# A change to a kernel

A Trainium2 kernel in Tile. Each change is traced through the code before it is run; then its result is given, and at the end why.

## The inputs

From the reference program:

~~~python
D_MODEL = 1024
BATCH = 1
SEQ = 1024
DEPTH = 1
D_MIX = D_MODEL
D_RWKV = D_MIX // 2
D_CONV = D_MIX - D_RWKV
HEAD_DIM = 64
N_RWKV_HEADS = D_RWKV // HEAD_DIM
N_CONV_GROUPS = D_CONV // HEAD_DIM
W_LORA = 32
A_LORA = 32
V_LORA = 32
G_LORA = 96
CONV_WIDTH = 31
FFN_CONV_WIDTH = 3
D_FF = 2816
GLU_COLS = 2 * D_CONV
RWKV_COLS = 3 * D_RWKV + W_LORA + A_LORA + G_LORA
COLS_FIRST = GLU_COLS + RWKV_COLS
COLS_REST = COLS_FIRST + V_LORA
RMS_EPS = 1e-6
LN_EPS = 1e-5
GN_EPS = 64e-5
kernel_name = "rwkv7_conformer_hymba_convffn_trunk"
_drawn_inputs = setup_inputs
def setup_inputs(seed: int = 0) -> dict:
    key = jax.random.key(seed)
    ks = iter(jax.random.split(key, 40))
    f32 = jnp.float32
    def nrm(shape, scale):
        return jax.random.normal(next(ks), shape, f32) * scale
    def unif(shape, lo, hi):
        return jax.random.uniform(next(ks), shape, f32, lo, hi)
    L, Lr = DEPTH, DEPTH - 1
    return {
        "x": nrm((BATCH, SEQ, D_MODEL), 1.0),
        "w_in_first": nrm((D_MODEL, COLS_FIRST), D_MODEL ** -0.5),
        "mu_first": unif((RWKV_COLS,), 0.0, 1.0),
        "w_in_rest": nrm((Lr, D_MODEL, COLS_REST), D_MODEL ** -0.5),
        "mu_rest": unif((Lr, RWKV_COLS + V_LORA), 0.0, 1.0),
        "vres_v0": nrm((Lr, D_RWKV), 0.5),
        "vres_up": nrm((Lr, V_LORA, D_RWKV), 0.1),
        "decay_w0": unif((L, D_RWKV), -6.0, 1.0),
        "decay_up": nrm((L, W_LORA, D_RWKV), 0.1),
        "iclr_a0": nrm((L, D_RWKV), 0.5),
        "iclr_up": nrm((L, A_LORA, D_RWKV), 0.1),
        "gate_up": nrm((L, G_LORA, D_RWKV), G_LORA ** -0.5),
        "k_k": 0.85 + nrm((L, D_RWKV), 0.05),
        "k_a": 1.0 + nrm((L, D_RWKV), 0.05),
        "r_k": nrm((L, N_RWKV_HEADS, HEAD_DIM), 0.1),
        "lnx_g": 1.0 + nrm((L, D_RWKV), 0.05),
        "lnx_b": nrm((L, D_RWKV), 0.01),
        "cconv_w": nrm((L, CONV_WIDTH, D_CONV), CONV_WIDTH ** -0.5),
        "cconv_b": nrm((L, D_CONV), 0.01),
        "cln_g": 1.0 + nrm((L, D_CONV), 0.05),
        "cln_b": nrm((L, D_CONV), 0.01),
        "w_out": nrm((L, D_MIX, D_MODEL), D_MIX ** -0.5),
        "norm_pre_mix": 1.0 + nrm((L, D_MODEL), 0.05),
        "norm_post_mix": 1.0 + nrm((L, D_MODEL), 0.05),
        "norm_pre_ffn": 1.0 + nrm((L, D_MODEL), 0.05),
        "norm_post_ffn": 1.0 + nrm((L, D_MODEL), 0.05),
        "ffn_up": nrm((L, D_MODEL, 2 * D_FF), D_MODEL ** -0.5),
        "ffn_conv_w": nrm((L, FFN_CONV_WIDTH, 2 * D_FF), FFN_CONV_WIDTH ** -0.5),
        "ffn_conv_b": nrm((L, 2 * D_FF), 0.01),
        "ffn_down": nrm((L, D_FF, D_MODEL), D_FF ** -0.5),
    }
def setup_inputs(seed=0):
    import zlib
    import numpy as np
    out = dict(_drawn_inputs(seed))
    spreads = {}
    factors = {'decay_up': 3.732, 'lnx_b': 8.0, 'cconv_b': 4.803, 'cln_b': 8.0, 'ffn_conv_b': 7.022}
    for name, (base, spread) in spreads.items():
        noise = np.random.default_rng([zlib.crc32(name.encode()), seed]).standard_normal(out[name].shape)
        drawn = base * np.exp(spread * noise) if base else spread * noise
        out[name] = __import__('jax').numpy.asarray(drawn.astype(out[name].dtype))
    for name, factor in factors.items():
        out[name] = (out[name] * factor).astype(out[name].dtype)
    return out
~~~

## The kernel

This version passes the check below. Parts that the changes do not touch are left out, as marked.

~~~python
import math
from contextlib import ExitStack, contextmanager
from itertools import islice
from types import SimpleNamespace
import numpy as np
import concourse.bacc as bacc
import concourse.bass as bass
import concourse.mybir as mybir
import concourse.tile as tile
from concourse.bass_utils import run_bass_kernel_spmd
F32 = mybir.dt.float32
F32R = mybir.dt.float32r
BF16 = mybir.dt.bfloat16
AF = mybir.ActivationFunctionType
ALU = mybir.AluOpType
AX = mybir.AxisListType
PSUM = bass.MemoryType.PSUM
DRAM = bass.MemoryType.DRAM
P = 128
SEQ = 1024
D = 1024
KT = D // P
HALF = 512
QUARTER = 256
CH = 64
NCH = QUARTER // CH
NH = 8
D_RWKV = 512
D_CONV = 512
W_LORA = 32
A_LORA = 32
G_LORA = 96
CONV_W = 31
D_FF = 2816
FT = D_FF // P
GLU = 2 * D_CONV
RMS_EPS = 1e-6
LN_EPS = 1e-5
GN_EPS = 64e-5
DECAY = math.exp(-0.5)
BUFS = {"v": 2, "gd": 1, "pt": 4, "kk": 1, "l8": 5, "ca": 6, "ck": 6, "r": 2,
        "bvg": 2, "mixr": 1, "co": 6, "c": 4, "t2": 2, "ct": 1}
EARLY, EVERY = 8, 3
PRIO = {"top": 500, "rwkv": 1000, "norm": 200000, "conv": 300000, "proj": 400000}
PARAMS = [
    ("mu_r", 4), ("mu_k", 4), ("mu_v", 4), ("mu_wa", 1), ("mu_g", 1),
    ("k_k", 4), ("k_a", 4), ("r_k", 4), ("lnx_g", 4), ("lnx_b", 4),
    ("w0", 4), ("a0", 4), ("cb", 4), ("cln_g", 4), ("cln_b", 4),
    ("pre_mix", 8), ("pre_ffn", 8), ("cw", 4 * CONV_W),
    ("fw", 3 * 2 * FT), ("fb", 2 * FT),
]
POFF = {}
_o = 0
for _n, _c in PARAMS:
    POFF[_n] = _o
    _o += _c
NPAR = _o
CONSTS = [("ident", 128), ("blk", 128), ("mask", 65), ("scan", 256)]
COFF = {}
_o = 0
for _n, _c in CONSTS:
    COFF[_n] = (_o, _o + _c)
    _o += _c
NCONST = _o
def constants():
    c = np.zeros((P, NCONST), np.float32)
    def put(name, v):
        c[:, COFF[name][0]:COFF[name][1]] = v
    i = np.arange(P)
    put("ident", np.eye(P))
    put("blk", (i[:, None] // 64) == (i[None, :] // 64))
    put("mask", (i[:, None] % CH) <= np.arange(-1, CH)[None, :])
    put("scan", (np.arange(QUARTER) % CH != 0)[None, :])
    return c
class Trunk:
    def __init__(self, ctx, tc, a):
        self.ctx, self.tc, self.nc, self.a = ctx, tc, tc.nc, a
        self.at = dict(PRIO)
        self.n = 0
    def nm(self, s):
        self.n += 1
        return f"{s}_{self.n}"
    @contextmanager
    def stream(self, name):
        old, self.tc.cur_priority = self.tc.cur_priority, self.at[name]
        yield
        self.at[name], self.tc.cur_priority = self.tc.cur_priority, old
    def bank(self, tag="pb"):
        return self.psum.tile([P, 512], F32, tag=tag, bufs=self.banks[tag], name=self.nm(tag))
    def tl(self, tag, shape, dt=F32):
        return self.mix.tile(shape, dt, tag=tag, bufs=BUFS[tag], name=self.nm(tag))
    def par(self, name, j, n=P):
        c = POFF[name] + j
        return self.params[:n, c:c + 1]
    def con(self, name):
        return self.const[:, COFF[name][0]:COFF[name][1]]
    def mm(self, out, lhsT, rhs, start=True, stop=True, skip=False):
        return self.nc.tensor.matmul(out, lhsT, rhs, start=start, stop=stop, skip_group_check=skip)
    def after(self, i, first):
        self.tc.add_manual_dep(
            i.ins, first.ins.name,
            mybir.DependencyInfo(mybir.DependencyClass.NoSync, mybir.DependencyReason.DATA),
            reason="the bank's first matmul clears it")
    def transpose(self, out, in_, n=P):
        self.nc.tensor.transpose(out, in_, self.con("ident")[:n, :n])
    def rstd(self, out, ssum, scale, eps, tag="var"):
        n = out.shape[1]
        v = self.small.tile([P, 8], F32, tag=tag, bufs=2, name=self.nm("var"))
        self.nc.vector.tensor_scalar(v[:, :n], ssum, scale, eps, ALU.mult, ALU.add)
        self.nc.gpsimd.tensor_tensor(out, v[:, :n], self.mhalf[:, :n], ALU.pow)
    def split(self, hi, lo, src, pool=False):
        eng = self.nc.gpsimd if pool else self.nc.vector
        return self.nc.scalar.copy(hi, src), eng.tensor_tensor(lo, src, hi.bitcast(F32), ALU.subtract)
    def weight(self, src, shape, held=False):
        with self.tc.high_priority():
            raw = self.wp.tile(shape, F32, tag="wr", bufs=3, name=self.nm("wr"))
            self.nc.sync.dma_start(raw, src)
            if held:
                hi, lo = (self.hp.tile(shape, F32R, tag="h", name=self.nm("w")) for _ in range(2))
            else:
                hi, lo = (self.wp.tile(shape, F32R, tag=t, bufs=2, name=self.nm(t)) for t in ("wh", "wl"))
            self.split(hi, lo, raw, True)
        return hi, lo
    def setup(self):
        nc, tc, ctx, a = self.nc, self.tc, self.ctx, self.a
        pool = lambda name, **kw: ctx.enter_context(tc.tile_pool(name=name, bufs=1, **kw))
        self.cp = pool("const")
        self.small = ctx.enter_context(tc.tile_pool(name="small", bufs=4))
        self.wp = ctx.enter_context(tc.tile_pool(name="wp", bufs=1))
        self.hp = ctx.enter_context(tc.tile_pool(name="hp", bufs=2 * KT))
        self.dp = pool("dram", space=DRAM)
        self.rowp = pool("rowp")
        cp = self.cp
        self.params = cp.tile([P, NPAR], F32, name="params")
        self.const = cp.tile([P, NCONST], F32, name="const")
        with tc.high_priority():
            nc.sync.dma_start(self.const[:, :P], a["consts"][:, :P])
        nc.sync.dma_start(self.params, a["params"])
        nc.sync.dma_start(self.const[:, P:], a["consts"][:, P:])
        self.mhalf = cp.tile([P, 8], F32, name="mhalf")
        nc.gpsimd.memset(self.mhalf, -0.5)
        self.mixd = self.dp.tile([SEQ, D], F32, name="mixd")
        self.x1d = self.dp.tile([SEQ, D], F32, name="x1d")
        self.ssq = cp.tile([P, 8, 4], F32, name="ssq")
        self.ecarry = cp.tile([P, 2, EARLY, 2], F32, name="ecarry")
    def setup_mixer(self, ctx):
        nc, tc, a = self.nc, self.tc, self.a
        pool = lambda name, bufs=1: ctx.enter_context(tc.tile_pool(name=name, bufs=bufs))
        cp = pool("mconst")
        self.mix = pool("mix")
        self.psum = ctx.enter_context(tc.tile_pool(name="psum", bufs=1, space=PSUM))
        self.banks = {"pb": 2, "pn": 1, "pe": 2}
        self.xs = [self.psum.tile([P, 512], F32, name=f"xs{g}") for g in range(2)]
        self.dw = cp.tile([P, 1024], F32, name="dw")
        self.Y = self.psum.tile([P, 512], F32, name="Y")
        self.lora = cp.tile([P, 2, D_RWKV], F32, name="lora")
        nc.sync.dma_start(self.lora, a["lora"])
        n = POFF["k_k"]
        self.omu = cp.tile([P, n], F32, name="omu")
        nc.vector.tensor_scalar(self.omu, self.params[:, :n], -1.0, 1.0, ALU.mult, ALU.add)
        ka = POFF["k_a"]
        self.hw0 = cp.tile([P, 8], F32, name="hw0")
        nc.vector.tensor_scalar(self.hw0, self.params[:, POFF["w0"]:POFF["w0"] + 8], 0.5, None, ALU.mult)
        self.ka = cp.tile([P, 8], F32, name="ka")
        ka = self.params[:, POFF["k_a"]:POFF["k_a"] + 4]
        nc.vector.tensor_scalar(self.ka[:, 0:4], ka, 0.5, None, ALU.mult)
        nc.vector.tensor_scalar(self.ka[:, 4:8], ka, -0.5, 1.0, ALU.mult, ALU.add)
        cw = self.params[:, POFF["cw"]:POFF["cw"] + 4 * CONV_W]
        nc.vector.tensor_scalar(cw, cw, 0.5, None, ALU.mult)
        self.carry = cp.tile([P, n], F32, name="carry")
        self.ccarry = cp.tile([P, 4, CONV_W - 1], F32, name="ccarry")
    def channels(self, rows, gname, hs, toks, tags=("pn",)):
        nc = self.nc
        n = len(rows) * P
        per = 512 // n
        for b, k0 in enumerate(range(0, KT, per)):
            ps = self.bank(tags[b % len(tags)])
            for i in range(per):
                k = k0 + i
                for t, row in enumerate(rows):
                    o = (k % 4) * P
                    self.transpose(ps[:, i * n + t * P:i * n + (t + 1) * P], row[k // 4][:, o:o + P])
            for i in range(per):
                g = self.par(gname, k0 + i)
                hi, lo = hs[k0 + i]
                pv = ps[:, i * n:(i + 1) * n]
                self.mark_hi = nc.scalar.activation(hi[:, toks], pv, AF.Copy, scale=g)
                self.mark_lo = nc.vector.scalar_tensor_tensor(lo[:, toks], pv, g, hi[:, toks].bitcast(F32), ALU.mult, ALU.subtract)
    def pairs(self, what):
        return [tuple(self.hp.tile([P, HALF], F32R, tag="h", name=self.nm(what)) for _ in range(2))
                for _ in range(KT)]
    def load_rows(self, h, rows):
        for t, row in enumerate(rows):
            rs = slice(h * HALF + t * P, h * HALF + (t + 1) * P)
            for j in range(2):
                self.nc.sync.dma_start(row[j], self.a["x"][rs, j * 512:(j + 1) * 512])
    def norm_rows(self, rows):
        nc = self.nc
        for t, row in enumerate(rows):
            ss = self.small.tile([P, 4], F32, tag="ss", name=self.nm("ss"))
            if t % 2:
                bs = self.small.tile([P, 4, 6], F32, tag="gn", bufs=3, name=self.nm("bs"))[:, 0:2]
                for j in range(2):
                    nc.vector.bn_stats(bs[:, j], row[j])
                nc.vector.bn_aggr(ss[:, 0:2], bs)
                nc.vector.scalar_tensor_tensor(ss[:, 2:3], ss[:, 0:1], ss[:, 0:1], ss[:, 1:2], ALU.mult, ALU.add)
            else:
                for j in range(2):
                    junk = self.tl("pt", [P, 512])
                    nc.scalar.activation(junk, row[j], AF.Square, accum_out=ss[:, j:j + 1])
                nc.vector.tensor_tensor(ss[:, 2:3], ss[:, 0:1], ss[:, 1:2], ALU.add)
            self.rstd(ss[:, 3:4], ss[:, 2:3], 1.0 if t % 2 else 1.0 / D, RMS_EPS)
            nc.scalar.activation(row[0], row[0], AF.Copy, scale=ss[:, 3:4])
            nc.vector.tensor_scalar(row[1], row[1], ss[:, 3:4], None, ALU.mult)
    def project(self, src, m, hs):
        ps = self.bank()
        for j in range(2):
            wh, wl = self.weight(src[j], [P, 4, m])
            for kk in range(4):
                hi, lo = hs[4 * j + kk]
                first, last = j == 0 and kk == 0, j == 1 and kk == 3
                self.mm(ps[:m], wh[:, kk], hi, start=first, stop=False)
                self.mm(ps[:m], wh[:, kk], lo, start=False, stop=False)
                self.mm(ps[:m], wl[:, kk], hi, start=False, stop=last)
        return ps
    def shift(self, ps, out, mu, h, n=P):
        nc = self.nc
        m = self.params[:n, mu:mu + 1]
        with self.tc.high_priority():
            nc.scalar.activation(out, ps[:n], AF.Copy, scale=self.omu[:n, mu:mu + 1])
            if h == 1:
                nc.vector.scalar_tensor_tensor(
                    out[:, 0:1], self.carry[:n, mu:mu + 1], m, out[:, 0:1], ALU.mult, ALU.add)
            else:
                nc.vector.tensor_copy(self.carry[:n, mu:mu + 1], ps[:n, HALF - 1:HALF])
            nc.vector.scalar_tensor_tensor(
                out[:, 1:], ps[:n, :HALF - 1], m, out[:, 1:], ALU.mult, ALU.add)
    def wa_in(self, h, hs, st):
        nc = self.nc
        ps = self.project(self.a["w_wa"], 64, hs)
        wa = self.dw[0:64, 0:HALF]
        self.shift(ps, wa, POFF["mu_wa"], h, 64)
        nc.scalar.activation(wa[:W_LORA], wa[:W_LORA], AF.Tanh)
        st["wa"] = wa
    def gate_in(self, h, hs, st):
        nc = self.nc
        ps = self.project(self.a["w_g"], G_LORA, hs)
        g = self.tl("gd", [G_LORA, HALF])
        self.shift(ps, g, POFF["mu_g"], h, G_LORA)
        nc.scalar.activation(g, g, AF.Tanh, scale=0.5)
        nc.vector.tensor_scalar(g, g, 0.5, 0.5, ALU.mult, ALU.add)
        st["g"] = g
    def rkv_in(self, h, hs, st, name):
        name, pp = name
        j = "rkv".index(name)
        if name == "v":
            t = self.tl("v", [P, 2, HALF])
        else:
            t = self.row("row", 4).rearrange("p (l t) -> p l t", l=2)
        for l in range(2):
            i = 4 * j + 2 * pp + l
            self.shift(self.project(self.a["w_in"][i], P, hs), t[:, l], POFF["mu_r"] + i, h)
        st[name, pp] = t
    def glu_in(self, h, hs, st, i):
        nc, a = self.nc, self.a
        ps2 = self.project(a["w_in"][16 + i], P, hs)
        c = self.tl("c", [P, CONV_W - 1 + HALF])
        with self.tc.high_priority():
            nc.scalar.activation(c[:, CONV_W - 1:], ps2, AF.Tanh, scale=0.5)
# ... lines 270 to 274 left out
        with self.tc.high_priority():
            nc.vector.scalar_tensor_tensor(c[:, CONV_W - 1:], c[:, CONV_W - 1:], 1.0, ps1, ALU.add, ALU.mult)
        if h == 0:
            nc.gpsimd.tensor_copy(self.ccarry[:, i], c[:, HALF:])
        st["c", i] = c
    def conv(self, st, i, pool=False):
        nc = self.nc
        c, co = st["c", i], self.tl("co", [P, HALF])
        st["co", i] = co
        w = lambda j: self.par("cw", i * CONV_W + j)
        nc.scalar.activation(co, c[:, :HALF], AF.Identity, scale=w(0), bias=self.par("cb", i))
        for j in range(1, CONV_W):
            if pool:
                t = self.tl("ct", [P, HALF])
                nc.scalar.activation(t, c[:, j:j + HALF], AF.Copy, scale=w(j))
                nc.gpsimd.tensor_tensor(co, co, t, ALU.add)
                continue
            nc.vector.scalar_tensor_tensor(co, c[:, j:j + HALF], w(j), co, ALU.mult, ALU.add)
    def conv_norm(self, st):
        nc = self.nc
        co = [st["co", i] for i in range(4)]
        for t in range(4):
            sl = slice(t * P, (t + 1) * P)
            ps = self.bank("pn")
            for i in range(4):
                self.transpose(ps[:, i * P:(i + 1) * P], co[i][:, sl])
            bs = self.small.tile([P, 6], F32, tag="cs", name=self.nm("bs"))
            nc.vector.bn_stats(bs, ps)
            mv = self.small.tile([P, 4], F32, tag="cs", name=self.nm("mv"))
            nc.vector.bn_aggr(mv[:, 0:2], bs)
            self.rstd(mv[:, 2:3], mv[:, 1:2], 1.0, LN_EPS, "cv")
            xn = self.tl("t2", [P, D_CONV])
            nc.vector.tensor_scalar(xn, ps, mv[:, 0:1], mv[:, 2:3], ALU.subtract, ALU.mult)
            ps = self.bank("pn")
            for i in range(4):
                self.transpose(ps[:, i * P:(i + 1) * P], xn[:, i * P:(i + 1) * P])
            for i in range(4):
                nc.scalar.activation(co[i][:, sl], ps[:, i * P:(i + 1) * P], AF.Silu,
                                     bias=self.par("cln_b", i), scale=self.par("cln_g", i))
    def elementwise(self, q, st):
        nc = self.nc
        off = (q % 2) * QUARTER
        tok = slice(off, off + QUARTER)
        w3 = lambda t: t.rearrange("p l (c t) -> p l c t", c=NCH)
        flat = lambda t: t.rearrange("p l t -> p (l t)")
        temp = lambda: self.tl("pt", [P, 2, QUARTER])
        halves = [slice(l * QUARTER, (l + 1) * QUARTER) for l in range(2)]
        w = SimpleNamespace(off=off, st=st, GD=[], bon=[], R=[], CA=[], CK=[], bv=[])
        w.GE = self.small.tile([P, NCH, NH], F32, tag="GE", bufs=2, name=self.nm("GE"))
        w.AR, w.BK = (self.tl("l8", [P, 4, NCH, 2, CH]) for _ in range(2))
        kk4 = self.tl("kk", [P, 4, QUARTER])
        for pp in range(2):
            k, kk = st["k", pp][:, :, tok], kk4[:, 2 * pp:2 * pp + 2]
            ss = self.bank("pe")
            for l in range(2):
                nc.scalar.activation(kk[:, l], k[:, l], AF.Square, scale=self.par("k_k", 2 * pp + l))
            self.mm(ss, self.con("blk"), flat(kk))
            nc.vector.tensor_scalar(flat(kk), ss, 1e-24, None, ALU.max)
        nc.scalar.activation(kk4, kk4, AF.Ln)
        nc.scalar.activation(kk4, kk4, AF.Exp, scale=-0.5)
        for pp in range(2):
            r, k = (st[n, pp][:, :, tok] for n in "rk")
            ar, bk = w.AR[:, 2 * pp:2 * pp + 2], w.BK[:, 2 * pp:2 * pp + 2]
            kk, sg, aa, e = kk4[:, 2 * pp:2 * pp + 2], temp(), temp(), temp()
            wf, av = self.bank("pe"), self.bank("pe")
            for l in range(2):
# ... lines 341 to 357 left out
            gd = self.small.tile([P, 2 * NCH], F32, tag="gd", bufs=4, name=self.nm("gd"))
# ... lines 359 to 377 left out
    def scores(self, w, j):
        nc = self.nc
        AR, BK = w.AR, w.BK
        if j == 0:
            w.L = self.tl("l8", [P, NCH * NH, CH])
        Lq = w.L
        mask = lambda o: self.con("mask")[:, o:o + CH].unsqueeze(1).broadcast_to([P, 4, CH])
        for c in (2 * j, 2 * j + 1):
            CA = self.tl("ca", [P, NH, CH])
# ... lines 387 to 397 left out
    def keys(self, w):
        nc = self.nc
        for pp in range(2):
            bv = w.BK[:, 2 * pp:2 * pp + 2].rearrange("p l c a t -> p (l c) (a t)")
            ge = w.GD[pp].unsqueeze(2).broadcast_to([P, 2 * NCH, 2 * CH])
            nc.vector.tensor_tensor(bv, bv, ge, ALU.mult)
        for c in range(NCH):
# ... lines 405 to 407 left out
            CK = self.tl("ck", [P, NH, CH])
            w.CK.append(CK)
            nc.scalar.copy(CK, ps.rearrange("p (h t) -> p h t", h=NH))
        w.RT = RT = self.tl("l8", [P, NCH * NH, CH])
        nc.gpsimd.memset(RT[32:64, :, 0:32], 0.0)
        rv = RT.rearrange("p (c q d) t -> p d q c t", c=NCH, q=4)
# ... lines 414 to 417 left out
    def bonus(self, w):
        nc = self.nc
        st, off = w.st, w.off
        for j in range(2):
            bo = self.bank("pe")
            b = self.tl("bvg", [P, 4, P])
            for pp in range(2):
                self.mm(bo[:, pp * 256:(pp + 1) * 256], self.con("blk"), w.bon[pp][:, :, j * P:(j + 1) * P])
# ... lines 426 to 430 left out
    def inverses(self, w):
# ... lines 432 to 439 left out
        for j in range(1, 31):
            n = 31 - j
            tmp = self.small.tile([P, 240], F32, tag="sub", bufs=1, name=self.nm("sub"))
            tv = tmp[64:128, :n * j].rearrange("p (i c) -> p i c", i=n)
            nc.vector.tensor_tensor(tv, dv[:, j + 1:, j:j + 1].broadcast_to([64, n, j]),
                                    dv[:, j:j + 1, :j].broadcast_to([64, n, j]), ALU.mult)
            nc.vector.tensor_tensor(dv[:, j + 1:, :j], dv[:, j + 1:, :j], tv, ALU.add)
    def merge(self, w):
        nc = self.nc
        Lq, Dq = w.L, self.dw.rearrange("p (i j) -> p i j", i=32)
        RT = w.RT
# ... lines 451 to 456 left out
        for c in range(NCH):
            tm = Dq[32:64, 16 + 8 * (c % 2):24 + 8 * (c % 2)]
            ps = self.xs[c % 2]
            us = slice(8 * c, 8 * c + 8)
            heads = lambda t: t.rearrange("p (u t) -> p u t", u=8)
            for u in range(8):
                g = 8 * c + u
# ... lines 464 to 472 left out
    def values(self, w, c):
        R = w.R[c]
        for g in range(2):
            ps = self.xs[g][0:64, 256:512]
            for l in range(2):
                self.transpose(ps[:, l * P:(l + 1) * P],
                               w.st["v", g][:, l, w.off + c * CH:w.off + (c + 1) * CH])
            self.nc.scalar.copy(R[0:64, 4 * g:4 * g + 4], ps.rearrange("p (h t) -> p h t", h=4))
    def recurrence(self, w, c, mixr, last):
        nc = self.nc
        Lq, RT, R, CA, CK, Y = w.L, w.RT, w.R[c], w.CA[c], w.CK[c], self.Y
        yr = slice(64 * (c % 2), 64 * (c % 2) + 64)
        heads = lambda t: t.rearrange("p (h t) -> p h t", t=CH)
        if not last:
            nxt = self.tl("r", [P, NH, CH])
            if c == NCH - 1:
                self.R = nxt
# ... lines 490 to 492 left out
        for g in range(2):
            hs = range(4 * g, 4 * g + 4)
            gs = slice(4 * g, 4 * g + 4)
            xs = self.xs[g]
            o = lambda h, b=0: slice(b + (h % 4) * CH, b + (h % 4 + 1) * CH)
            for h in hs:
                self.mm(xs[0:64, o(h)], Lq[:, c * NH + h], R[:, h])
# ... lines 500 to 506 left out
            XG = self.small.tile([P, 4, CH], F32, tag="XG", bufs=2, name=self.nm("XG"))
            nc.scalar.copy(XG[0:64], heads(xs[0:64, 0:256]))
            if not last:
                nc.gpsimd.tensor_tensor(XG[64:128], R[64:128, gs],
                                        w.GE[64:128, c, gs].unsqueeze(2).broadcast_to([64, 4, CH]), ALU.mult)
            for h in hs:
                self.mm(xs[64:128, o(h)], RT[0:64, c * NH + h], XG[0:64, h % 4])
            nc.scalar.copy(R[64:128, gs], heads(xs[64:128, 0:256]))
            if not last:
                for h in hs:
                    self.mm(xs[64:128, o(h, 256)], CK[:, h], R[:, h])
                nc.vector.tensor_tensor(nxt[64:128, gs], heads(xs[64:128, 256:512]), XG[64:128], ALU.add)
            for h in hs:
                self.mm(Y[yr, h * CH:(h + 1) * CH], CA[:, h], R[:, h], start=False, stop=True, skip=True)
        if c % 2:
            o = w.off + (c - 1) * CH
            nc.scalar.copy(mixr[:, :, o:o + P], Y.rearrange("p (a t) -> p a t", a=4))
    def finish(self, w, j, mixr):
        nc = self.nc
        ts = slice(w.off + j * P, w.off + (j + 1) * P)
        ms = mixr[:, :, ts]
        y = ms.rearrange("p a (b t) -> p a b t", b=2)
        y2 = self.bank("pe").rearrange("p (a b t) -> p a b t", a=4, b=2)
        s = self.small.tile([P, 3, 4, 2], F32, tag="gn", name=self.nm("gn"), bufs=3)
        bc = lambda t: t.unsqueeze(3).broadcast_to([P, 4, 2, CH])
        f8 = lambda t: t.rearrange("p a b -> p (a b)")
        nc.vector.tensor_reduce(s[:, 0], y, AX.X, ALU.add)
        nc.vector.tensor_scalar(s[:, 0], s[:, 0], -1.0 / CH, None, ALU.mult)
        nc.vector.tensor_tensor(y, y, bc(s[:, 0]), ALU.add)
        nc.scalar.activation(y2, y, AF.Square)
        nc.vector.tensor_reduce(s[:, 1], y2, AX.X, ALU.add)
        self.rstd(f8(s[:, 2]), f8(s[:, 1]), 1.0 / CH, GN_EPS, "gv")
        nc.vector.tensor_tensor(y, y, bc(s[:, 2]), ALU.mult)
        ps, gp = self.bank("pe"), self.bank("pe")
        for p in range(4):
            o = slice(p * P, (p + 1) * P)
            self.transpose(ps[:, o], ms[:, p])
        for p in range(4):
            o = slice(p * P, (p + 1) * P)
            self.mm(gp[:, o], self.lora[:G_LORA, 1, o], w.st["g"][:, ts])
        for p in range(4):
            nc.scalar.activation(ms[:, p], ps[:, p * P:(p + 1) * P], AF.Identity,
                                 bias=self.par("lnx_b", p), scale=self.par("lnx_g", p))
        nc.vector.tensor_tensor(ms, ms, w.bv[j], ALU.add)
        nc.vector.tensor_tensor(ms, ms, gp.rearrange("p (a t) -> p a t", a=4), ALU.mult)
    def w_out(self, h, mixr, co):
        nc = self.nc
        if h == 0:
            acts = self.pairs("m")
        else:
            acts = []
            for tags in (("l8", "l8"), ("l8", "l8")):
                two = [self.tl(n, [P, 4, HALF], F32R) for n in tags]
                acts += [tuple(b[:, k] for b in two) for k in range(4)]
        for k in range(KT):
            self.split(*acts[k], mixr[:, k] if k < 4 else co[k - 4])
        def evac(ch, pss):
            for b, ps in enumerate(pss):
                o = self.tl("t2", [P, 512])
                junk = self.small.tile([P, 256], BF16, tag="jk", bufs=1, name=self.nm("jk"))
                with self.tc.high_priority():
                    nc.vector.tensor_copy(o, ps)
                    for t in range(2):
                        tt = 4 * h + 2 * b + t
                        c = slice(t * 256, (t + 1) * 256)
                        nc.scalar.activation(junk, ps[:, c], AF.Square, accum_out=self.ssq[:, tt, ch:ch + 1])
                r = h * HALF + b * 256
                nc.sync.dma_start(
                    self.mixd[r:r + 256, ch * 256:(ch + 1) * 256].rearrange("(t p) c -> p t c", t=2),
                    o.rearrange("p (t c) -> p t c", t=2))
        for ch in range(4):
            pss = [self.bank(), self.bank()]
            first = [None, None]
            for k2 in range(KT // 2):
                wh, wl = self.weight(self.a["w_out"][ch, k2], [P, 2, 256])
                for t in range(4):
                    for kk in range(2):
                        k = 2 * k2 + kk
                        hi, lo = acts[k]
                        s = slice(t * P, (t + 1) * P)
                        out = pss[t // 2][:, (t % 2) * 256:(t % 2 + 1) * 256]
                        start = k == 0 and t % 2 == 0
                        i = self.mm(out, hi[:, s], wh[:, kk], start=start, stop=False, skip=True)
                        if start:
                            first = i
                        elif k == 0 and kk == 0:
                            self.after(i, first)
                        self.mm(out, hi[:, s], wl[:, kk], start=False, stop=False, skip=True)
                        self.mm(out, lo[:, s], wh[:, kk], start=False, stop=k == KT - 1, skip=True)
            evac(ch, pss)
    def setup_ffn(self, ctx):
        nc, tc = self.nc, self.tc
        pool = lambda name, bufs=1: ctx.enter_context(tc.tile_pool(name=name, bufs=bufs))
        cp = pool("fconst")
        self.psum = ctx.enter_context(tc.tile_pool(name="psum2", bufs=1, space=PSUM))
        self.banks = {"pb": 6, "pn": 2}
        self.nrowp = pool("nrowp")
        self.ap = pool("actp", 2 * FT)
        self.f2p = pool("f2p", 6)
        self.post_mix, self.post_ffn = (cp.tile([P, D], F32, name=n) for n in ("post_mix", "post_ffn"))
        nc.sync.dma_start(self.post_mix, self.a["post_mix"].broadcast_to([P, D]))
        nc.sync.dma_start(self.post_ffn, self.a["post_ffn"].broadcast_to([P, D]))
        self.fcarry = cp.tile([P, 2, FT, 2], F32, name="fcarry")
        self.fss = cp.tile([P, 8, 2], F32, name="fss")
    def row(self, tag, n):
        return (self.rowp if tag == "row" else self.nrowp).tile([P, D], F32, tag=tag, bufs=n, name=self.nm(tag))
    def norm_ffn(self, h, row, pieces, post, hs, ahead=2, tags=("pn",)):
        nc = self.nc
        rows = []
        def channels(tp):
            if not tp:
                hs.extend(self.pairs("f"))
            self.channels(rows[2 * tp:2 * tp + 2], "pre_ffn", hs, slice(tp * 256, (tp + 1) * 256), tags)
        for t in range(4):
            if t == ahead:
                channels(0)
            tt = 4 * h + t
            rs = slice(tt * P, (tt + 1) * P)
            m, xs = row(), pieces()
            nc.sync.dma_start(m, self.mixd[rs])
            cut = lambda c: slice(c * 512, (c + 1) * 512)
            for c, x in enumerate(xs):
                nc.sync.dma_start(x, self.a["x"][rs, cut(c)])
            s = self.small.tile([P, 4], F32, tag="ss", name=self.nm("ss"))
            nc.vector.tensor_reduce(s[:, 0:1], self.ssq[:, tt], AX.X, ALU.add)
            self.rstd(s[:, 1:2], s[:, 0:1], 1.0 / D, RMS_EPS)
            nc.vector.scalar_tensor_tensor(m, m, s[:, 1:2], post, ALU.mult, ALU.mult)
            for c, x in enumerate(xs):
                nc.vector.tensor_tensor(x, x, m[:, cut(c)], ALU.add)
                nc.sync.dma_start(self.x1d[rs, cut(c)], x)
                nc.scalar.activation(m[:, cut(c)], x, AF.Square, accum_out=s[:, 2 + c:3 + c])
            nc.vector.tensor_tensor(s[:, 2:3], s[:, 2:3], s[:, 3:4], ALU.add)
            self.rstd(s[:, 3:4], s[:, 2:3], 1.0 / D, RMS_EPS)
            nc.scalar.activation(m[:, cut(0)], xs[0], AF.Copy, scale=s[:, 3:4])
            nc.vector.tensor_scalar(m[:, cut(1)], xs[1], s[:, 3:4], None, ALU.mult)
            rows.append((m[:, :512], m[:, 512:]))
            yield
        channels(1)
    def ffn_pair(self, h, hs, i, temp, out=None):
        nc = self.nc
        accs = []
        for br in range(2):
            ch = br * FT + i
            ps = self.project(self.a["ffn_up"][ch], P, hs)
            acc = temp()
            carry = (self.ecarry if i < EARLY else self.fcarry)[:, br, i]
            w = lambda j: self.par("fw", j * 2 * FT + ch)
            with self.tc.high_priority():
                nc.scalar.activation(acc, ps, AF.Identity, scale=w(2), bias=self.par("fb", ch))
                if h == 0:
                    nc.scalar.copy(carry, ps[:, HALF - 2:])
                for j in (1, 0):
                    o = 2 - j
                    nc.vector.scalar_tensor_tensor(acc[:, o:], ps[:, :HALF - o], w(j), acc[:, o:], ALU.mult, ALU.add)
                    if h == 1:
                        nc.vector.scalar_tensor_tensor(acc[:, :o], carry[:, j:], w(j), acc[:, :o],
                                                       ALU.mult, ALU.add)
            accs.append(acc)
        nc.scalar.activation(accs[0], accs[0], AF.Gelu_apprx_tanh)
# ... lines 666 to 668 left out
    def act_pair(self, src):
        hi = self.ap.tile([P, HALF], F32R, tag="act", name=self.nm("ahi"))
        lo = self.ap.tile([P, HALF], F32R, tag="act", name=self.nm("alo"))
        return (hi, lo), self.split(hi, lo, src)
    def ffn_up(self, h, hs, side, every, early=()):
        temp = lambda: self.f2p.tile([P, HALF], F32, tag="f2", name=self.nm("acc"))
        acts = [self.act_pair(e)[0] for e in early]
        for i in range(len(early), FT):
            pair, marks = self.act_pair(self.ffn_pair(h, hs, i, temp))
            acts.append(pair)
            if (i - len(early)) % every == every - 1:
                with self.tc.issue_after(marks[0].ins), self.tc.issue_after(marks[1].ins):
                    next(side, None)
        return acts
    def ffn_out(self, tt, f, x, ps):
        nc = self.nc
        rs = slice(tt * P, (tt + 1) * P)
        cut = lambda c: slice(c * 512, (c + 1) * 512)
        s = self.small.tile([P, 2], F32, tag="ss", name=self.nm("ss"))
        nc.vector.tensor_tensor(s[:, 0:1], self.fss[:, tt, 0:1], self.fss[:, tt, 1:2], ALU.add)
        self.rstd(s[:, 1:2], s[:, 0:1], 1.0 / D, RMS_EPS)
        for c in (1, 0):
            cs = cut(c)
            nc.vector.scalar_tensor_tensor(f[:, cs], ps if c else f[:, cs], s[:, 1:2], self.post_ffn[:, cs],
                                           ALU.mult, ALU.mult)
        for c, eng in ((1, nc.vector), (0, nc.gpsimd)):
            cs = cut(c)
            eng.tensor_tensor(x[:, cs], x[:, cs], f[:, cs], ALU.add)
            nc.sync.dma_start(self.a["out"][rs, cs], x[:, cs])
    def ffn_down(self, h, acts, out):
        nc = self.nc
        rows = [None] * 4
        def evac(t, ch, ps):
            tt = 4 * h + t
            if ch == 0:
                rows[t] = self.row("row", 4), self.row("nrow", 4)
                nc.sync.dma_start(rows[t][1], self.x1d[tt * P:(tt + 1) * P])
            f, x = rows[t]
            junk = self.f2p.tile([P, 512], F32, tag="f2", name=self.nm("junk"))
            with self.tc.high_priority():
                nc.scalar.activation(junk, ps, AF.Square, accum_out=self.fss[:, tt, ch:ch + 1])
                if ch == 0:
                    nc.vector.tensor_copy(f[:, :512], ps)
                elif h:
                    out(tt, f, x, ps)
                else:
                    nc.vector.tensor_copy(f[:, 512:], ps)
                    out(tt, f, x, f[:, 512:])
        def mms(ps, k, t, wh, wl):
            hi, lo = acts[k]
            s = slice(t * P, (t + 1) * P)
            self.mm(ps, hi[:, s], wh, start=k == 0, stop=False)
            self.mm(ps, hi[:, s], wl, start=False, stop=False)
            self.mm(ps, lo[:, s], wh, start=False, stop=k == FT - 1)
        for ch in range(2):
            pss = [self.bank() for _ in range(4)]
            held = KT if h == 1 and ch == 1 else 0
            for k in range(FT - held):
                w = self.weight(self.a["ffn_down"][ch, k], [P, 512])
                for t in range(4):
                    mms(pss[t], k, t, *w)
            ws = [self.weight(self.a["ffn_down"][ch, k], [P, 512], True) for k in range(FT - held, FT)]
            for t in range(4):
                for i, w in enumerate(ws):
                    mms(pss[t], FT - held + i, t, *w)
                evac(t, ch, pss[t])
    def run(self):
        self.setup()
        sts = [{}, {}]
        with ExitStack() as ctx:
            self.setup_mixer(ctx)
            h0, early = self.mixer(sts)
        with ExitStack() as ctx:
            self.setup_ffn(ctx)
            h1 = []
            row = lambda: self.row("nrow", 4)
            norm = self.norm_ffn(1, row, lambda: (lambda t: (t[:, :512], t[:, 512:]))(row()), self.post_mix, h1, 3)
            acts = self.ffn_up(0, h0, islice(norm, 3), EVERY, early)
            list(norm)
            outs = []
            self.ffn_down(0, acts, lambda *a: outs.append(a))
            acts = self.ffn_up(1, h1, (self.ffn_out(*a) for a in outs), 2)
            self.ffn_down(1, acts, self.ffn_out)
    def mixer(self, sts):
        nc, tc = self.nc, self.tc
        W = [None] * 4
        mixes = [None] * 2
        def project(h, hs, names):
            with self.stream("proj"):
                for n in names.split():
                    if n == "w":
                        self.wa_in(h, hs, sts[h])
                    elif n == "g":
                        self.gate_in(h, hs, sts[h])
                    elif n[0] == "u":
                        self.glu_in(h, hs, sts[h], int(n[1]))
                    else:
                        self.rkv_in(h, hs, sts[h], (n[0], int(n[1])))
        def elementwise(q):
            with self.stream("rwkv"):
                W[q] = self.elementwise(q, sts[q // 2])
        def chunk(q, c):
            with self.stream("rwkv"):
                if c == 0:
                    W[q].R.append(self.R)
                self.values(W[q], c)
                self.recurrence(W[q], c, mixes[q // 2], q == 3 and c == NCH - 1)
        def step(fn, q, *args):
            if q < 4:
                with self.stream("rwkv"):
                    fn(W[q], *args)
        def prepare(q):
            c = lambda i: chunk(q - 1, i) if q else None
            f = lambda i: step(self.finish, q - 1, i, mixes[(q - 1) // 2]) if q else None
            c(0)
            step(self.scores, q, 0)
            step(self.scores, q, 1)
            c(1)
            step(self.inverses, q)
            c(2)
            f(0)
            c(3)
            step(self.keys, q)
            f(1)
            if q != 2:
                step(self.bonus, q)
        def conv(h, tiles, q=None, g=None):
            if q is None:
                with ExitStack() as gate, self.stream("conv"):
                    if g is not None:
                        gate.enter_context(self.tc.issue_after(W[g].mark.ins))
                    for i in tiles:
                        self.conv(sts[h], i, True)
                return
            with self.stream("conv"), self.tc.issue_after(W[q].mark.ins):
                for i in tiles:
                    self.conv(sts[h], i)
        def conv_norm(h):
            with self.stream("conv"):
                self.conv_norm(sts[h])
        def channels(rows, hs):
            with self.stream("norm"):
                self.channels(rows, "pre_mix", hs, slice(0, HALF), ("pn", "pb", "pb"))
        cut = lambda t: (t[:, :512], t[:, 512:])
        with self.stream("norm"):
            two = [self.tl("l8", [P, 2, D]) for _ in range(2)]
            rows = [cut(two[t // 2][:, t % 2]) for t in range(4)]
            with self.tc.high_priority():
                self.load_rows(0, rows)
            self.norm_rows(rows)
        hs = self.pairs("h")
        channels(rows, hs)
        self.R = self.tl("r", [P, NH, CH])
        nc.vector.memset(self.R[64:128], 0.0)
        project(0, hs, "k0 k1 w r0 r1")
        with self.stream("norm"):
            two = self.tl("mixr", [P, 2, D])
            rows = [cut(two[:, t]) for t in range(2)]
            rows += [tuple(self.tl(n, [P, 512]) for _ in range(2)) for n in ("ck", "co")]
            self.load_rows(1, rows)
            with tc.issue_after(self.mark_hi.ins), tc.issue_after(self.mark_lo.ins):
# ... lines 830 to 838 left out
        project(0, hs, "u2 u3")
        hs = self.pairs("h")
        channels(rows, hs)
        mixes[0] = self.tl("mixr", [P, 4, HALF])
        prepare(1)
        project(1, hs, "k0 k1 w r0 r1")
        step(self.merge, 1)
        elementwise(2)
        conv(0, (2, 3, ), 1)
        conv_norm(0)
        project(1, hs, "u0 u1 u2 u3")
        prepare(2)
        project(1, hs, "v0 v1 g")
        step(self.bonus, 2)
        step(self.merge, 2)
        elementwise(3)
        conv(1, (0,))
        conv(1, (1,), 2)
        with self.stream("proj"):
            self.w_out(0, mixes[0], [sts[0]["co", i] for i in range(4)])
        mixes[1] = self.tl("mixr", [P, 4, HALF])
        prepare(3)
        step(self.merge, 3)
        with self.stream("top"):
            post = self.tl("kk", [P, D])
            nc.sync.dma_start(post, self.a["post_mix"].broadcast_to([P, D]))
            h0 = []
            list(self.norm_ffn(0, lambda: self.row("row", 4), lambda: [self.tl("pt", [P, HALF]) for _ in range(2)], post, h0,
                               2, ("pn", "pb", "pb")))
        conv(1, (2,), None, 3)
        conv(1, (3,), None, 3)
        conv_norm(1)
        early = []
        with self.stream("proj"):
            for i in range(0, EARLY, 2):
                two = self.row("row", 4)
                for l in range(2):
                    early.append(self.ffn_pair(0, h0, i + l, lambda: self.tl("pt", [P, HALF]),
                                               two[:, l * HALF:(l + 1) * HALF]))
        prepare(4)
        with self.stream("proj"):
            self.w_out(1, mixes[1], [sts[1]["co", i] for i in range(4)])
        return h0, early
def pack(ins):
    f = lambda n: np.asarray(ins[n], np.float32)
    out = {}
    out["x"] = f("x").reshape(SEQ, D)
    w = f("w_in_first")
    def kmajor(cols):
        m = cols.shape[1]
        return np.ascontiguousarray(cols.reshape(2, 4, P, m).transpose(0, 2, 1, 3))
    q0 = GLU
# ... lines 891 to 900 left out
    def rows(m, nk):
        return np.ascontiguousarray(m.reshape(nk, P, 2, 512).transpose(2, 0, 1, 3))
# ... lines 903 to 908 left out
    def pad(v):
        r = np.zeros(P, np.float32)
        r[:v.size] = v
        return r
# ... lines 913 to 925 left out
    out["consts"] = constants()
    out["post_mix"] = f("norm_post_mix")
    out["post_ffn"] = f("norm_post_ffn")
    return out
def build(nc, arrays):
    a = {n: nc.dram_tensor(n, v.shape, F32, kind="ExternalInput").ap() for n, v in arrays.items()}
    a["out"] = nc.dram_tensor("out", (SEQ, D), F32, kind="ExternalOutput").ap()
    with tile.TileContext(nc, schedule_with_timeline_sim=True) as tc, ExitStack() as ctx:
        Trunk(ctx, tc, a).run()
def kernel(**inputs):
    arrays = pack(inputs)
    nc = bacc.Bacc("TRN2", target_bir_lowering=False, num_devices=1)
    build(nc, arrays)
    res = run_bass_kernel_spmd(nc, [arrays], core_ids=[0])
    return np.asarray(res.results[0]["out"]).reshape(np.shape(inputs["x"]))
~~~

## The check

Each version is built for the chip and then run in the instruction-level simulator with its race detector on. The run must end, and the outputs must be finite and agree with the reference within bounds. A version can fail by a data race, a semaphore race, a deadlock, NaN or inf, wrong values, a read of memory that it has not written, or a refusal by the build. The simulator fills memory that was never written with NaN and refuses most reads of bytes that still belong to an earlier tile. Tile gives a tile its slot at its first write; tiles of one tag take their slots in the order in which the code first writes them, while other ready work may be reordered; a deadlock over slots is found when the kernel is built. The race detector takes semaphore waits and drains, with what follows from them, as order. Queue order serves between TensorE's matmuls and transposes, except in the row-tile case below; on another engine it does not order a compute instruction's write after an earlier compute instruction's read, whatever the distance. It also counts as data races, when nothing orders them, two engines on one PSUM bank and 32-partition quadrant, reads included; two matmuls from different row tiles of one tiling mode into one bank and quadrant; and two Pool instructions in which different Q7 cores both read or both write the same 16 partitions, the cores being counted from each operand's start partition. A wait on an engine's compute instruction covers its earlier compute instructions. Most reads of SBUF or PSUM bytes last written under another tensor's name are refused, padding included.

## Change 1, to the kernel above

~~~diff
--- before.py
+++ after.py
@@ -39,7 +39,7 @@
 GN_EPS = 64e-5
 DECAY = math.exp(-0.5)
 BUFS = {"v": 2, "gd": 1, "pt": 4, "kk": 1, "l8": 5, "ca": 6, "ck": 6, "r": 2,
-        "bvg": 2, "mixr": 1, "co": 6, "c": 4, "t2": 2, "ct": 1}
+        "bvg": 2, "mixr": 1, "co": 5, "po": 2, "c": 4, "t2": 2, "ct": 1}
 EARLY, EVERY = 8, 3
 PRIO = {"top": 500, "rwkv": 1000, "norm": 200000, "conv": 300000, "proj": 400000}
 PARAMS = [
@@ -560,12 +560,14 @@
                 acts += [tuple(b[:, k] for b in two) for k in range(4)]
         for k in range(KT):
             self.split(*acts[k], mixr[:, k] if k < 4 else co[k - 4])
-        def evac(ch, pss):
+        def evac(ch, pss, post):
             for b, ps in enumerate(pss):
                 o = self.tl("t2", [P, 512])
                 junk = self.small.tile([P, 256], BF16, tag="jk", bufs=1, name=self.nm("jk"))
                 with self.tc.high_priority():
-                    nc.vector.tensor_copy(o, ps)
+                    nc.vector.tensor_tensor(
+                        o.rearrange("p (t c) -> p t c", t=2), ps.rearrange("p (t c) -> p t c", t=2),
+                        post.unsqueeze(1).broadcast_to([P, 2, 256]), ALU.mult)
                     for t in range(2):
                         tt = 4 * h + 2 * b + t
                         c = slice(t * 256, (t + 1) * 256)
@@ -575,6 +577,8 @@
                     self.mixd[r:r + 256, ch * 256:(ch + 1) * 256].rearrange("(t p) c -> p t c", t=2),
                     o.rearrange("p (t c) -> p t c", t=2))
         for ch in range(4):
+            post = self.tl("po", [P, 256])
+            nc.sync.dma_start(post, self.a["post_mix"][:, ch * 256:(ch + 1) * 256].broadcast_to([P, 256]))
             pss = [self.bank(), self.bank()]
             first = [None, None]
             for k2 in range(KT // 2):
@@ -593,7 +597,7 @@
                             self.after(i, first)
                         self.mm(out, hi[:, s], wl[:, kk], start=False, stop=False, skip=True)
                         self.mm(out, lo[:, s], wh[:, kk], start=False, stop=k == KT - 1, skip=True)
-            evac(ch, pss)
+            evac(ch, pss, post)
     def setup_ffn(self, ctx):
         nc, tc = self.nc, self.tc
         pool = lambda name, bufs=1: ctx.enter_context(tc.tile_pool(name=name, bufs=bufs))
@@ -603,14 +607,13 @@
         self.nrowp = pool("nrowp")
         self.ap = pool("actp", 2 * FT)
         self.f2p = pool("f2p", 6)
-        self.post_mix, self.post_ffn = (cp.tile([P, D], F32, name=n) for n in ("post_mix", "post_ffn"))
-        nc.sync.dma_start(self.post_mix, self.a["post_mix"].broadcast_to([P, D]))
+        self.post_ffn = cp.tile([P, D], F32, name="post_ffn")
         nc.sync.dma_start(self.post_ffn, self.a["post_ffn"].broadcast_to([P, D]))
         self.fcarry = cp.tile([P, 2, FT, 2], F32, name="fcarry")
         self.fss = cp.tile([P, 8, 2], F32, name="fss")
     def row(self, tag, n):
         return (self.rowp if tag == "row" else self.nrowp).tile([P, D], F32, tag=tag, bufs=n, name=self.nm(tag))
-    def norm_ffn(self, h, row, pieces, post, hs, ahead=2, tags=("pn",)):
+    def norm_ffn(self, h, row, pieces, hs, ahead=2, tags=("pn",)):
         nc = self.nc
         rows = []
         def channels(tp):
@@ -630,9 +633,8 @@
             s = self.small.tile([P, 4], F32, tag="ss", name=self.nm("ss"))
             nc.vector.tensor_reduce(s[:, 0:1], self.ssq[:, tt], AX.X, ALU.add)
             self.rstd(s[:, 1:2], s[:, 0:1], 1.0 / D, RMS_EPS)
-            nc.vector.scalar_tensor_tensor(m, m, s[:, 1:2], post, ALU.mult, ALU.mult)
             for c, x in enumerate(xs):
-                nc.vector.tensor_tensor(x, x, m[:, cut(c)], ALU.add)
+                nc.vector.scalar_tensor_tensor(x, m[:, cut(c)], s[:, 1:2], x, ALU.mult, ALU.add)
                 nc.sync.dma_start(self.x1d[rs, cut(c)], x)
                 nc.scalar.activation(m[:, cut(c)], x, AF.Square, accum_out=s[:, 2 + c:3 + c])
             nc.vector.tensor_tensor(s[:, 2:3], s[:, 2:3], s[:, 3:4], ALU.add)
@@ -742,7 +744,7 @@
             self.setup_ffn(ctx)
             h1 = []
             row = lambda: self.row("nrow", 4)
-            norm = self.norm_ffn(1, row, lambda: (lambda t: (t[:, :512], t[:, 512:]))(row()), self.post_mix, h1, 3)
+            norm = self.norm_ffn(1, row, lambda: (lambda t: (t[:, :512], t[:, 512:]))(row()), h1, 3)
             acts = self.ffn_up(0, h0, islice(norm, 3), EVERY, early)
             list(norm)
             outs = []
@@ -860,10 +862,8 @@
         prepare(3)
         step(self.merge, 3)
         with self.stream("top"):
-            post = self.tl("kk", [P, D])
-            nc.sync.dma_start(post, self.a["post_mix"].broadcast_to([P, D]))
             h0 = []
-            list(self.norm_ffn(0, lambda: self.row("row", 4), lambda: [self.tl("pt", [P, HALF]) for _ in range(2)], post, h0,
+            list(self.norm_ffn(0, lambda: self.row("row", 4), lambda: [self.tl("pt", [P, HALF]) for _ in range(2)], h0,
                                2, ("pn", "pb", "pb")))
         conv(1, (2,), None, 3)
         conv(1, (3,), None, 3)
~~~

### Trace

1. The diff, in order.
 - `BUFS`: `co` goes from 6 to 5 slots of [P,512] F32; new tag `po` has 2 slots.
 - `evac` takes `post`. Its `tensor_copy(o, ps)` becomes a VectorE multiply of a `pb` bank by a broadcast `po` tile into a `t2` tile.
 - The `w_out` chunk loop allocates `po` [P,256] and loads it from `post_mix` columns `ch*256:(ch+1)*256`; the call passes it on.
 - `setup_ffn` drops `self.post_mix` and its DMA.
 - `norm_ffn` loses `post`, and its two VectorE steps become one `scalar_tensor_tensor` into `x`.
 - `run` and `mixer` calls follow. In `mixer` the `kk`-tagged `post` and its DMA go.

2. Space. One `co` slot is 512 × 4 = 2048 bytes per partition. Two `po` slots are 2 × 256 × 4 = 2048 bytes. The mix pool total is unchanged. `kk` stays at 4096 bytes because `kk4` is [P,4,256]. `fconst` shrinks by 4096 bytes. No growth anywhere.

3. Does `co` with 5 slots close a cycle? The printed first writes in code order are:
 - #1 and #2: the half-1 rows, `for n in ("ck", "co")`, two tiles each;
 - #3 to #6: conv of half 0. `conv(0, (2, 3, ), 1)` is printed; tiles 0 and 1 must come from the left-out mixer lines, since `conv_norm(0)` reads `st["co", 0]` and `st["co", 1]`;
 - #7: `conv(1, (0,))`; #8: `conv(1, (1,), 2)`;
 - #9 and #10: tiles 2 and 3 of half 1, after `w_out(0, ...)`.

4. Slot trips with 5. #1 to #5 find free slots. #6 (half 0, tile 3) needs #1 or #2 gone. Their last reader is `channels(rows, hs)`, printed before `prepare(1)` and before `conv(0, (2, 3, ), 1)`. That call needs 16 `h` slots, freed by the end of `project(0, "u2 u3")`. Those projections need `c` tiles: four slots for the four half-0 tiles, so they do not wait on conv. #6 gets a slot, and #7 takes the other row slot.

5. #8 is the changed case. With 6 slots it took a sixth slot; now it must wait for one of #3 to #6. Those are last read by `self.split(*acts[k], ... co[k - 4])` in `w_out(0)`, which is written later than `conv(1, (1,), 2)`. The question is whether `w_out(0)` needs anything that sits behind #8.

6. What `w_out(0)` needs:
 - `mixes[0]`, finished by `finish` on q=1 inside `prepare(2)`, already traced;
 - `self.pairs("m")`, 16 `h` slots, freed after all `project(1, ...)` calls, which end with `v0 v1 g`. Their `u0..u3` take `c` slots freed by the half-0 convs #3 to #6, not by #8;
 - `pb` banks, freed by `shift`, GLU work and its own `evac`;
 - `t2` tiles, taken before it only by `conv_norm(0)`, complete before #8 matters;
 - weights `wr`, `wh`, `wl`, which no conv uses.
 Non-pool `conv` allocates only `co`, so #8 holds no slot while it waits. Its `issue_after(W[2].mark.ins)` adds edges into the conv instructions, none from `w_out` to them. Other ready work may be moved ahead of a tile waiting for a slot, so `w_out(0)` proceeds and frees #3 onwards. The stall costs time but has no back edge.

7. #9 and #10 need two more half-0 slots; the same splits in `w_out(0)` free all four. At the end #7 to #10 are live together, four of five. `conv(1, (2,), None, 3)` and its successor are written under an `issue_after` on `W[3].mark`, made by `step(self.merge, 3)`, whose hidden lines are not guessed at; nothing printed makes that mark depend on `co`. The tag closes.

8. `po` slots. `w_out(0)` writes four, `w_out(1)` four. For ch=0 and 1 the slots are free; ch=2 waits for both multiplies of `evac(0, ...)`; ch=3 for those of `evac(1, ...)`; the first of `w_out(1)` for `evac(2, ...)` of half 0. Each wait points to an earlier chunk whose matmuls need no later `post`. Closed.

9. Who writes `po`? The added `nc.sync.dma_start(post, ...)` fills all 256 columns on 128 partitions before the read in `evac`. The source is `f("norm_post_mix")`, shape (1, 1024) from `nrm((L, D_MODEL), 0.05)` with L=1; the slice gives (1,256), broadcast to [128,256]. The last slice is 768:1024, inside bounds. A repeated DMA source is allowed by the Trainium skill's DMA page.

10. Is the multiply legal? Operands: `ps` in PSUM, `post` in SBUF, output `o` in SBUF F32. The Trainium skill's PSUM page limits a VectorE instruction to one PSUM tensor input, and there is one. Shapes: `ps` [P,512] viewed as [P,2,256]; `post.unsqueeze(1).broadcast_to([P, 2, 256])` has the same shape; `o` likewise. A step of 0 on a middle input dimension is the form `mask` uses with `unsqueeze(1).broadcast_to`. All start at partition 0. SBUF inputs number one, so the quadrant hazard does not arise.

11. Column meaning. `out = pss[t // 2][:, (t % 2) * 256:...]` puts two token tiles side by side, each holding output columns ch*256 onward. Index (t, c) in the view multiplies by `post_mix[ch*256 + c]`: right for t=0 and t=1. The store to `self.mixd[r:r + 256, ch * 256:...]` keeps that layout.

12. Does the sum of squares now include the gain? The Square still reads `ps[:, c]`, not `o`, so `ssq` is of the unscaled mix. `norm_ffn` then computes x + (mix·g)·rstd; formerly x + (mix·rstd)·g. These agree up to rounding. Both halves pass through the same `w_out`, so neither norm loses or doubles the gain.

13. Bank access. VectorE reads `ps` and ScalarE reads the same bank. Tile's same-bank dependency serialises the two engines, and the multiply touches exactly the bank that the copy touched. The bank is released only after all readers.

14. The fused `scalar_tensor_tensor(x, m[:, cut(c)], s[:, 1:2], x, ALU.mult, ALU.add)`: in0 `m`, scalar [P,1], in1 and output the same `x` at the same addresses with the same step, so each element is read before its own write. `x` was loaded by `self.a["x"]`, `m` by `self.mixd[rs]`, `s` by `rstd`; each is a tracked tile. For c=0 the next Square overwrites `m[:, :512]` after this read; for c=1 the second half is still raw `mixd` data, as needed. The final scaled writes to `m` come last. Every column of `m` used by `channels` is rewritten from `xs`.

15. Removed waits. `norm_ffn(0)` used to wait for `kk` to be freed by `elementwise(3)` through `post`; now it waits, among others, for `mixd`, `pt`, `row` and banks, but not for `kk`. Nothing used that wait to protect other bytes: `kk4` has its own tile dependencies. Removing an allocation from a one-slot tag cannot add a cycle. `self.post_mix` had its only printed reader in `run`, which no longer names it, and every printed `norm_ffn` call has the new argument list: half 0 passes `h0, 2, (...)`, half 1 passes `h1, 3`.

16. Weighing. The riskiest point is #8 of `co`, now waiting on a later-written reader; it closes because `w_out(0)` takes nothing that tile 1 of half 1 produces or holds. The remaining doubt is the left-out mixer and ring lines. The arithmetic and the operands hold, so the forecast is that the build finds a schedule and the outputs agree.

Verdict before the run: it passes the check (chance of passing: 87 in 100).

### Result

The version passed the check.

## Why change 1 passed

A near version was refused by the build:

~~~text
ValueError: Not enough space for pool "mix" with 128.5 kb per partition, max_allocated=0 in MemoryType.SB. There was 124.625 kb per partition left
  Pool allocated at kernel.py:150
  line 938, in kernel: build(nc, arrays)
  line 933, in build: with tile.TileContext(nc, schedule_with_timeline_sim=True) as tc, ExitStack() as ctx:
~~~

From that version to this one:

~~~diff
--- before.py
+++ after.py
@@ -40,5 +40,5 @@
 DECAY = math.exp(-0.5)
 BUFS = {"v": 2, "gd": 1, "pt": 4, "kk": 1, "l8": 5, "ca": 6, "ck": 6, "r": 2,
-        "bvg": 2, "mixr": 1, "co": 6, "c": 4, "t2": 2, "ct": 1}
+        "bvg": 2, "mixr": 1, "co": 5, "po": 2, "c": 4, "t2": 2, "ct": 1}
 EARLY, EVERY = 8, 3
 PRIO = {"top": 500, "rwkv": 1000, "norm": 200000, "conv": 300000, "proj": 400000}
@@ -138,6 +138,4 @@
         nc.sync.dma_start(self.params, a["params"])
         nc.sync.dma_start(self.const[:, P:], a["consts"][:, P:])
-        self.post_mix = cp.tile([P, D], F32, name="post_mix")
-        nc.sync.dma_start(self.post_mix, self.a["post_mix"].broadcast_to([P, D]))
         self.mhalf = cp.tile([P, 8], F32, name="mhalf")
         nc.gpsimd.memset(self.mhalf, -0.5)
@@ -563,5 +561,5 @@
         for k in range(KT):
             self.split(*acts[k], mixr[:, k] if k < 4 else co[k - 4])
-        def evac(ch, pss):
+        def evac(ch, pss, post):
             for b, ps in enumerate(pss):
                 o = self.tl("t2", [P, 512])
@@ -570,5 +568,5 @@
                     nc.vector.tensor_tensor(
                         o.rearrange("p (t c) -> p t c", t=2), ps.rearrange("p (t c) -> p t c", t=2),
-                        self.post_mix[:, ch * 256:(ch + 1) * 256].unsqueeze(1).broadcast_to([P, 2, 256]), ALU.mult)
+                        post.unsqueeze(1).broadcast_to([P, 2, 256]), ALU.mult)
                     for t in range(2):
                         tt = 4 * h + 2 * b + t
@@ -580,4 +578,6 @@
                     o.rearrange("p (t c) -> p t c", t=2))
         for ch in range(4):
+            post = self.tl("po", [P, 256])
+            nc.sync.dma_start(post, self.a["post_mix"][:, ch * 256:(ch + 1) * 256].broadcast_to([P, 256]))
             pss = [self.bank(), self.bank()]
             first = [None, None]
@@ -598,5 +598,5 @@
                         self.mm(out, hi[:, s], wl[:, kk], start=False, stop=False, skip=True)
                         self.mm(out, lo[:, s], wh[:, kk], start=False, stop=k == KT - 1, skip=True)
-            evac(ch, pss)
+            evac(ch, pss, post)
     def setup_ffn(self, ctx):
         nc, tc = self.nc, self.tc
~~~

Space is the tightest place. At 512 × 4 bytes, one `co` slot is 2048 bytes; two `po` slots of `[P, 256]` F32 are also 2 × 1024 = 2048. `"co": 5, "po": 2` therefore leaves the mix pool at the original 128.5 KiB.

The near version used the original `BUFS` but held `self.post_mix = cp.tile([P, D], F32, name="post_mix")` in the const pool from `setup` on. That is 4096 bytes still resident when `mix` is placed. The message gives the room left as 124.625 KiB against 128.5. Taking those 4 KiB back gives 128.625, so this version fits with 0.125 KiB, or 128 bytes, to spare. The rule, that all live pools must fit in a partition, comes from the message. Keeping `"co": 6` beside `po` would need 130.5 KiB (not run).

The price is one `co` slot. The eighth `co` tile, from `conv(1, (1,), 2)`, now waits for the splits of `w_out(0, ...)`, written later. Those splits need `pairs("m")`, the finished mix and the normed half-0 `co` tiles, and the projections that free the pairs need `pb` banks; none of these is held by that tile, so the wait ends.

The values hold because the gain multiplies only `o`, while Square still reads `ps[:, c]`, and `s[:, 1:2]` is one factor per row.

On a chip. No chip run of this version is shown, and a pass in the simulator leaves that open.

The trace in hindsight. The forecast was right. Step 2 decided the space: its 2048 against 2048 bytes recount correctly, though it never formed the margin, which the near message puts at 128 bytes. Steps 5 and 6 decided the slots.

Step 5 is false in "With 6 slots it took a sixth slot": the sixth slot went to #6, and #8 took the second freed row slot. Its conclusion for 5 slots stands.

Steps 3 and 7 rested on left-out mixer and `merge` lines for conv tiles 0 and 1 and for `W[3].mark`. The pass settles that no slot cycle arises there, and that the broadcast operand and the in-place `scalar_tensor_tensor` are accepted with values inside the bounds.

To carry over. When a change makes a per-column constant available earlier in a nearly full kernel, add up every pool live at that moment in bytes. If a slot of another tag pays for it, walk that tag's first writes to check that the new wait does not depend on its own tile.
